# A change to a kernel

A Trainium2 kernel in Tile for eight cores. Each change is traced through the code before it is run; then its result is given, and at the end why.

## The inputs

From the reference program:

~~~python
D_MODEL = 1024
BATCH = 1
SEQ = 1024
DEPTH = 1
CHUNK = 64
D_PLE = 256
N_MIXERS = 4
D_GROUP = D_MODEL // N_MIXERS
D_MIX = N_MIXERS * D_GROUP
HEAD_DIM = 64
N_GROUP_HEADS = D_GROUP // HEAD_DIM
GMLP_BLOCK = 128
DN_CONV = 4
RW_DECAY_LORA = 64
RW_AAA_LORA = 64
RW_GATE_LORA = 128
RW_LNX_EPS = 64e-5
CONF_CONV = 31
D_FF = 256 * round(8 * D_MODEL / (3 * 256))
FFN_CONV = 3
NORM_EPS = 1e-6
LN_EPS = 1e-5
A_COLS = 2 * D_GROUP
B_COLS = 4 * D_GROUP + 2 * N_GROUP_HEADS
C_COLS = 3 * D_GROUP + RW_DECAY_LORA + RW_AAA_LORA + RW_GATE_LORA
D_COLS = 2 * D_GROUP
D_IN = A_COLS + B_COLS + C_COLS + D_COLS
kernel_name = 'hybrid_parallel_group_streaming_encoder'
_first_inputs = setup_float32
_narrow_inputs = setup_float32
~~~

The reference program's inputs, by name, type and shape, before any split over the cores:

~~~text
x: bfloat16 [1, 1024, 1024]
p: bfloat16 [1, 1, 1024, 256]
norm_mix_g: bfloat16 [1, 1024]
w_in: bfloat16 [1, 1024, 3080]
gmlp_v_g: bfloat16 [1, 256]
gmlp_v_b: bfloat16 [1, 256]
gmlp_w_s: bfloat16 [1, 4, 128, 128]
gmlp_b_s: bfloat16 [1, 4, 128]
dn_conv_w: bfloat16 [1, 4, 768]
dn_a_log: bfloat16 [1, 4]
dn_dt_bias: bfloat16 [1, 4]
dn_o_g: bfloat16 [1, 64]
rw_mu: bfloat16 [1, 1024]
rw_w0: bfloat16 [1, 256]
rw_w2: bfloat16 [1, 64, 256]
rw_a0: bfloat16 [1, 256]
rw_a2: bfloat16 [1, 64, 256]
rw_g2: bfloat16 [1, 128, 256]
rw_k_k: bfloat16 [1, 256]
rw_k_a: bfloat16 [1, 256]
rw_r_k: bfloat16 [1, 4, 64]
rw_lnx_g: bfloat16 [1, 256]
rw_lnx_b: bfloat16 [1, 256]
cf_conv_w: bfloat16 [1, 31, 256]
cf_conv_b: bfloat16 [1, 256]
cf_ln_g: bfloat16 [1, 256]
cf_ln_b: bfloat16 [1, 256]
w_out: bfloat16 [1, 1024, 1024]
norm_ffn_g: bfloat16 [1, 1024]
w_ffn_gate: bfloat16 [1, 1024, 2816]
w_ffn_up: bfloat16 [1, 1024, 2816]
ffn_conv_w: bfloat16 [1, 3, 2816]
w_ffn_down: bfloat16 [1, 2816, 1024]
norm_ple_g: bfloat16 [1, 1024]
w_ple_gate: bfloat16 [1, 1024, 1024]
w_ple_proj: bfloat16 [1, 256, 1024]
final_norm_g: bfloat16 [1024]
~~~

## The kernel

This version passes the check below. Parts that the changes do not touch are left out, as marked.

~~~python
from concourse import mybir
import concourse.bass as bass
from concourse.libnrt import PhysicalAddress, get_dma_mask_from_physical, logical_to_physical_core_id
F32 = mybir.dt.float32
BF = mybir.dt.bfloat16
U16 = mybir.dt.uint16
I32 = mybir.dt.int32
ALU = mybir.AluOpType
AF = mybir.ActivationFunctionType
GROUPS = [list(range(8))]
SHARD = ("core_a", "core_b", "hbm")
MUL, ADD, SUB, MAX = ALU.mult, ALU.add, ALU.subtract, ALU.max
def input_shard_spec():
    return {"p": (None, None, SHARD, None)}
def kernel(tc, ins, outs):
    nc = tc.nc
    V, A, G, T, SY = nc.vector, nc.scalar, nc.gpsimd, nc.tensor, nc.sync
    I = {k: v[tuple(slice(None) for _ in v.shape)] for k, v in ins.items()}
    pid = nc.partition_id()
    CA, CB, CC, CD = 0, 512, 1544, 2568
    with tc.sbuf_pool(name="res", bufs=1) as res, tc.psum_pool(name="ps", bufs=8) as psp:
        def sb(name, shape, dt=BF, pool=None, **kw):
            return (pool or res).tile(shape, dt, name=name, tag=kw.pop("tag", name), **kw)
        NB = {"R": 2, "D": 2, "F": 2, "P": 2}
        rot = [0]
        def ps(shape=(128, 512), dt=F32, g=None):
            if g is None:
                g = "RDFPRDFP"[rot[0] % 8]
                rot[0] += 1
            return psp.tile(list(shape), dt, name="ps" + g, tag="ps" + g, bufs=NB[g])
        def mm(out, lhsT, rhs, start=True, stop=True):
            T.matmul(out, lhsT, rhs, start=start, stop=stop)
        def bc(ap, n):
            return ap.unsqueeze(2).broadcast_to([ap.shape[0], ap.shape[1], n])
        def bc1(ap, n):
            return ap.unsqueeze(1).broadcast_to([ap.shape[0], n, ap.shape[1]])
        def tt(eng, out, a, b, op):
            eng.tensor_tensor(out=out, in0=a, in1=b, op=op)
        def ts(out, a, s1, s2, op0, op1=None, eng=None):
            kw = dict(op1=op1) if op1 is not None else {}
            (eng or V).tensor_scalar(out=out, in0=a, scalar1=s1, scalar2=s2, op0=op0, **kw)
        def stt(out, a, s, b, op0, op1):
            V.scalar_tensor_tensor(out=out, in0=a, scalar=s, in1=b, op0=op0, op1=op1)
        def after(ins):
            return tc.issue_after(ins)
        def last():
            return nc.cur_bb.bb.instructions[-1]
        v2 = lambda a: a.rearrange("p (a t) -> p a t", t=128)
        v4 = lambda a: a.rearrange("p (h c) -> p h c", h=4)
        wCA = sb("wCA", [128, 8, 1024], tag="CA")
        wBD = sb("wBD", [128, 8, 2056], tag="BD")
        wup = sb("wup", [128, 8, 2816], tag="U")
        wout = sb("wout", [128, 8, 1024], tag="D")
        def wcol(k, c0, n):
            if c0 < CB:
                return wBD[:, k, 1544 + c0:1544 + c0 + n]
            if c0 < CC:
                return wBD[:, k, c0 - CB:c0 - CB + n]
            if c0 < CD:
                return wCA[:, k, c0 - CC:c0 - CC + n]
            return wBD[:, k, 1032 + c0 - CD:1032 + c0 - CD + n]
# ... lines 62 to 64 left out
        fr = fr_cm.__enter__()
        def fb(name, shape, dt=BF, **kw):
            return sb(name, shape, dt, pool=fr, **kw)
        xh = fb("xh", [32, 1024], tag="c2c")
        r0 = sb("r0", [16, 128])
        r1 = sb("r1", [30, 128])
        r1b = sb("r1b", [22, 128])
        r2 = sb("r2", [128, 128])
        dtb = sb("dtb", [128, 12])
        w2_sb = sb("w2_sb", [64, 256])
        wa2 = sb("wa2", [128, 256])
        wg2 = sb("wg2", [128, 256])
        w0row = sb("w0row", [1, 256])
        cbrow = sb("cbrow", [1, 256])
        gb = sb("gb", [128, 6, 256])
        ogb = sb("ogb", [128, 64])
        wsr = sb("wsr", [128, 4, 128])
        f128 = lambda a: a.rearrange("(r c) -> r c", c=128)
        winv = I["w_in"][0].rearrange("(k p) n -> p k n", p=128)
        def ld_(eng, dst, src):
            eng.dma_start(out=dst, in_=src)
        def wload(c0, c1, w_, d0):
            for kk in (0, 4):
                ld_(SY, w_[:, kk:kk + 4, d0:d0 + c1 - c0], winv[:, kk:kk + 4, c0:c1])
        rows24 = lambda a: a.rearrange("k (r c) -> (k r) c", c=128)
        ident = sb("ident", [128, 128])
        V.memset(ident[:], 1.0)
        G.affine_select(out=ident[:], in_=ident[:], pattern=[[1, 128]], compare_op=ALU.is_equal, fill=0.0,
                        base=0, channel_multiplier=-1)
        ld_(G, r0[0:8, :], f128(I["norm_mix_g"][0]))
# ... lines 95 to 115 left out
        ld_(SY, wg2[:], I["rw_g2"][0])
        ld_(SY, r1b[0:2, :], I["rw_r_k"][0].rearrange("(a b) c -> a (b c)", b=2))
        ld_(SY, r1b[2:6, :], I["gmlp_b_s"][0])
        ld_(SY, r1b[6:14, :], f128(I["norm_ffn_g"][0]))
        ld_(SY, r1b[14:22, :], f128(I["norm_ple_g"][0]))
        ld_(SY, cbrow[:], I["cf_conv_b"])
        wload(CA, CA + 512, wBD, 1544)
        for j, n_ in enumerate(("rw_lnx_g", "rw_lnx_b", "cf_ln_g", "cf_ln_b", "gmlp_v_g", "gmlp_v_b")):
            ld_(SY, gb[:, j, :], I[n_].broadcast_to([128, 256]))
        ld_(SY, ogb[:], I["dn_o_g"].broadcast_to([128, 64]))
        ld_(SY, wsr[:], I["gmlp_w_s"][0].rearrange("h i j -> i h j"))
# ... lines 127 to 133 left out
        def warm(n, w_, m):
            pz = ps(g="F")
            for _ in range(n):
                mm(pz[:, 0:128], w_, m)
        warm(50, ident[:], ident[:])
        V.memset(dtb[:, 0:4], 0.0)
        mhalf = sb("mhalf", [128, 4], F32)
# ... lines 141 to 150 left out
        hsel = sb("hsel", [128, 2])
# ... lines 152 to 154 left out
        identp = sb("identp", [128, 64])
        V.tensor_copy(identp[0:64, :], ident[0:64, 0:64])
        V.tensor_copy(identp[64:128, :], ident[64:128, 64:128])
        def tri(t, op, st, cm, val=1.0, fill=0.0, base=0):
            V.memset(t, val)
            G.affine_select(out=t, in_=t, pattern=[[st, 128]], compare_op=op, fill=fill, base=base, channel_multiplier=cm)
# ... lines 161 to 177 left out
        def rsqrt(dst, src, n, np_=128):
            tt(G, dst, src, mhalf[0:np_, 0:n], ALU.pow)
# ... lines 180 to 182 left out
        def rstd_of(srcs, np_=128, log=True, half=False):
# ... lines 184 to 188 left out
            for n, s in enumerate(srcs):
                j = sb("sqj", [128, 512], BF)
                A.activation(j[0:np_, 0:s.shape[1]], s, AF.Square, scale=(2.0 if half else 1.0) / 32, accum_out=q[:, n:n + 1])
                if n == m - 2:
                    if m == 3:
# ... lines 194 to 196 left out
            if log:
                A.activation(q[:, 4:5], q[:, m - 1:m], AF.Ln, bias=q[:, m - 2:m - 1])
                A.activation(q[:, 3:4], q[:, 4:5], AF.Exp, scale=-0.5)
            else:
                tt(V, q[:, 4:5], q[:, m - 2:m - 1], q[:, m - 1:m], ADD)
                rsqrt(q[:, 3:4], q[:, 4:5], 1, np_)
            return q[:, 3:4]
        cv0 = sb("cv0", [128, 16], F32)
        pt = ps((128, 1024), BF, g="F")
        T.transpose(pt[:, 0:16], r0[:, :], ident[0:16, 0:16])
        V.tensor_copy(cv0[:], pt[:, 0:16])
        omu = sb("omu", [128, 8], F32)
# ... lines 209 to 216 left out
        V.bn_aggr(bah[:, 0:2], bnh[:])
        stt(bah[:, 2:3], bah[:, 0:1], bah[:, 0:1], bah[:, 1:2], MUL, ADD)
        A.activation(bah[:, 2:3], bah[:, 2:3], AF.Ln, bias=eps6[0:32, 0:1])
        A.activation(bah[:, 3:4], bah[:, 2:3], AF.Exp, scale=-0.5)
        rsh = bah[:, 3:4]
        xs = fb("xs", [128, 1024], tag="c2b")
        xsh = fb("xsh", [32, 1024], tag="c2a")
        ts(xs[:, 0:512], x_sb[:, 0:512], rs, None, MUL)
        A.activation(xs[:, 512:1024], x_sb[:, 512:1024], AF.Copy, scale=rs)
        pts = [ps((128, 8, 128), BF, g="RD"[n]) for n in range(2)]
        for k in range(8):
            T.transpose(pts[k // 4][:, k % 4, :], xs[:, k * 128:(k + 1) * 128], ident[:])
        tt(V, hnT[:, 0:4, 32:160], pts[0][:, 0:4, :], bc(cv0[:, 0:4], 128), MUL)
        for k in range(4, 8):
            A.activation(hnT[:, k, 32:160], pts[1][:, k - 4, :], AF.Copy, scale=cv0[:, k:k + 1])
        ts(rsh, rsh, flg[0:32], None, MUL)
        ts(xsh[:], xh[:], rsh, None, MUL)
        pt2 = ps((128, 1024), BF, g="F")
        p2v = pt2[:, 0:256].rearrange("p (k t) -> p k t", t=32)
        for k in range(8):
            T.transpose(p2v[:, k, :], xsh[:, k * 128:(k + 1) * 128], ident[0:32, 0:32])
        tt(V, hnT[:, :, 0:32], p2v, bc(cv0[:, 0:8], 32), MUL)
        hn_done = last()
        def proj(out, c0, t0, t1, n=128):
            for k in range(8):
                mm(out, wcol(k, c0, n), hnT[:, k, t0:t1], k == 0, k == 7)
        def projt(out, c0, n):
            for k in range(8):
                mm(out, hnT[:, k, 32:160], wcol(k, c0, n), k == 0, k == 7)
        pba = ps(g="D")
        projt(pba[:, 0:8], CB + 1024, 8)
        sm = fb("sm", [128, 96], F32)
        s4 = lambda i: sm[:, 4 * i:4 * i + 4]
# ... lines 250 to 253 left out
        tt(V, zb, pba[:, 0:8], dtb[:, 0:8], ADD)
        stt(zn, zb, -1.0, zb, MUL, ALU.min)
        A.activation(ze, zn, AF.Exp)
        A.activation(ea, dtb[:, 8:12], AF.Exp)
        A.activation(ex, ze[:, 4:8], AF.Ln, bias=1.0)
        with tc.issue_after(nc.cur_bb.bb.instructions[-1]):
            A.preload_act_table_set("exp_and_others")
        stt(gg, zb[:, 4:8], 0.0, ex, MAX, ADD)
        stt(gg, gg, -1.0, ea, MUL, MUL)
        stt(be, zb[:, 0:4], 0.0, ze[:, 0:4], ALU.is_ge, MAX)
        ts(tb, ze[:, 0:4], 1.0, None, ADD)
        V.reciprocal(tb, tb)
        tt(V, be, be, tb, MUL)
        cv1 = sb("cv1", [128, 52], F32)
        pt = ps((128, 1024), BF, g="F")
        T.transpose(pt[:, 0:30], r1[:, :], ident[0:30, 0:30])
        V.tensor_copy(cv1[:, 0:30], pt[:, 0:30])
        a0h = sb("a0h", [128, 2], F32)
        ts(a0h[:], cv1[:, 24:26], 0.5, None, MUL)
        kah = sb("kah", [128, 4], F32)
        ts(kah[:, 0:2], cv1[:, 28:30], 0.5, None, MUL)
        ts(kah[:, 2:4], cv1[:, 28:30], -0.5, 1.0, MUL, ADD)
        kks = sb("kks", [128, 2], F32)
        ts(kks[:], cv1[:, 26:28], 1.0 / 256, None, MUL)
        def diag(out, cols):
            n = out.shape[1]
            G.affine_select(out=out, in_=bc(cols, 128), pattern=[[0, n], [1, 128]], compare_op=ALU.is_equal, fill=0.0,
                            base=0, channel_multiplier=-1)
        dgd = fb("dgd", [128, 24, 128])
        diag(dgd[:], cv1[:, 0:24])
        Pm = fb("Pm", [128, 8, 128])
        order = [6, 7, 4, 5, 2, 3, 0, 1]
        def pgroup(g0, g="R"):
            gi = order[g0:g0 + 2]
            pz = ps(g=g)
            pv = pz[:, 0:258].rearrange("p (a t) -> p a t", t=129)
            for j, i in enumerate(gi):
                proj(pv[:, j, :], CC + i * 128, 31, 160)
            def mix(j):
                i = gi[j]
                tm = fb("tm%d" % (i % 2), [128, 128], F32)
                A.activation(tm[:], pv[:, j, 1:129], AF.Identity, scale=omu[:, i:i + 1])
                stt(Pm[:, i, :], pv[:, j, 0:128], cv0[:, 8 + i:9 + i], tm[:], MUL, ADD)
            mix(0)
            if g0 == 0:
                A.activation(txw[:], Pm[0:64, 6, :], AF.Tanh)
                with after(last()):
                    mix(1)
            else:
# ... lines 303 to 308 left out
        thw = fb("thw", [128, 256], F32, tag="t0")
        A.activation(thw[:], pw[:, 0:256], AF.Tanh, scale=0.5)
        ld = fb("ld", [128, 256])
        hE = 0.5 * 0.6065306597126334
# ... lines 313 to 318 left out
        A.activation(Ep[:], pc[:], AF.Exp)
        Em = fb("Em", [128, 2, 128], F32, tag="t1")
        A.activation(Em[:], pc[:, :, 0:128], AF.Exp, scale=-1.0)
        eC = fb("eC", [128, 2, 1], F32)
        A.activation(eC[:], pc[:, :, 128:129], AF.Exp, scale=-1.0)
        pG = ps(g="F")
        gh = fb("gh", [128, 2, 4])
# ... lines 326 to 343 left out
        pa = ps(g="F")
        tha = fb("tha", [128, 2, 128], F32, tag="t2")
        for j in range(2):
            mm(pa[:, j * 128:(j + 1) * 128], wa2[64:128, j * 128:(j + 1) * 128], Pm[64:128, 6, :])
            A.activation(tha[:, j, :], pa[:, j * 128:(j + 1) * 128], AF.Tanh, scale=0.5, bias=a0h[:, j:j + 1])
        kk0 = fb("kk0", [128, 2, 128], F32, tag="t3")
        kp = fb("kp", [128, 2, 128], F32, tag="t4")
# ... lines 351 to 353 left out
        sqk = fb("sqk", [128, 2, 128], tag="h0")
        A.activation(sqk[:], kk0[:], AF.Square)
        pk = ps(g="F")
        for j in range(2):
# ... lines 358 to 362 left out
        AR = fb("AR", [128, 2, 256])
        BK = fb("BK", [128, 2, 256])
        stt(AR[:, :, 0:128], kk0[:], -1.0, Ep[:, :, 128:256], MUL, MUL)
        ts(tha[:], tha[:], 0.5, 0.5, MUL, ADD)
        tt(V, kk0[:], kk0[:], tha[:], MUL)
# ... lines 368 to 373 left out
        pGm = ps((128, 4, 128), g="D")
        with after(pc_done):
            mm(pGm[:], ident[:], bc1(negm[:], 4), True, False)
        for h in range(4):
            for q in range(2):
# ... lines 379 to 386 left out
        def dn(g0, g="D"):
            pz = ps(g=g)
            pv = pz[:, 0:262].rearrange("p (a t) -> p a t", t=131)
            for j in range(2):
                proj(pv[:, j, :], CB + (g0 + j) * 128, 29, 160)
            A.copy(zq[:, g0:g0 + 2, :], pv)
            pcv = ps(g=g)
            for j in range(2):
# ... lines 395 to 397 left out
            ths = fb("ths%d" % (g0 // 2 % 2), [128, 256], F32)
            A.activation(ths[:], pcv[:, 0:256], AF.Tanh, scale=0.5)
            stt(qkv[:, g0:g0 + 2, :], v2(ths[:]), 1.0, v2(pcv[:, 0:256]), ADD, MUL)
        dn(2)
        lvm = sb("lvm", [128, 7, 128])
        with after(hn_done):
            io = sb("io", [128, 2, 128], I32)
            G.iota(io[:, 0, :], pattern=[[1, 128]], base=0, channel_multiplier=0)
# ... lines 406 to 415 left out
        sqq = fb("sqq", [128, 4, 128])
        A.activation(sqq[:, 2:4, :], qkv[:, 2:4, :], AF.Square)
        pq = ps(g="F")
        for j in (2, 3):
# ... lines 420 to 423 left out
        V.reciprocal(ck, sk)
        stt(nck, ck, -1.0, be, MUL, MUL)
        ts(ck, nck, -1.0, None, MUL)
        dn(0)
        scr = sb("scr", [128, 11264], tag="CA")
        def sv(o, n):
            return scr[:, o:o + n]
        cv2 = sb("cv2", [128, 128], F32)
        pt = ps((128, 1024), BF, g="F")
        T.transpose(pt[:, 0:128], r2[:, :], ident[:])
        V.tensor_copy(cv2[:], pt[:, 0:128])
        cvh = fb("cvh", [128, 62], F32)
# ... lines 436 to 444 left out
        def newX(li, gi):
            Xs[gi][li] = fb("X%d_%d" % (gi, li), [128, 4, 128], tag="X%d_%s" % (gi, li % 2 if li else "a"))
            G.tensor_copy(Xs[gi][li][:], bc1(ident[:], 4))
        for li in range(3):
            for gi in range(2):
                newX(li, gi)
        TTs = [v4(sv(gi * 512, 512)) for gi in range(2)]
        lvu = lvm[:].bitcast(U16)
        for gi in range(2):
            G.tensor_copy(TTs[gi], bc1(ident[:], 4))
        def half(ap, li, odd):
            b = 1 << li
            return ap.rearrange("p h (q o c) -> p h q o c", o=2, c=b)[:, :, :, odd, :]
        def full(ap, li):
            return ap.rearrange("p (h q c) -> p h q c", h=4, c=1 << li)
        Ts = [Xs[0][0][:], Xs[1][0][:]]
        def level0(gi, at):
            p1 = ps((128, 512), g="RD"[gi])
            for h in range(4):
                mm(p1[:, h * 64:h * 64 + 64].rearrange("p (q c) -> p q c", c=1), at[:, h, :], half(ident[:].unsqueeze(1), 0, 0)[:, 0])
            V.copy_predicated(half(TTs[gi], 0, 1), half(sup[:].bitcast(U16).unsqueeze(1), 0, 1)
                              .broadcast_to([128, 4, 64, 1]), half(at, 0, 1))
            V.copy_predicated(half(Ts[gi], 0, 0), half(lvu[:, 0, :].unsqueeze(1), 0, 0).broadcast_to([128, 4, 64, 1]),
                              full(p1[:, 0:256], 0))
        pAR = {}
        for h in (2, 3, 0, 1):
            o, j = (h % 2) * 64, h // 2
            pA = pAR[h] = ps(g="PR"[h // 2])
            for q in range(2):
                w_ = pA[:, q * 256:(q + 1) * 256]
                mm(w_[0:64], BK[o:o + 64, j, q * 128:q * 128 + 64], AR[o:o + 64, j, :])
                w3 = w_[64:128].rearrange("p (a t) -> p a t", t=128)
                mm(w3[:, :, 64:128], BK[o:o + 64, j, q * 128 + 64:q * 128 + 128],
                   AR[o:o + 64, j, :].rearrange("p (a t) -> p a t", t=128)[:, :, 64:128])
                mm(w3[:, :, 0:64], BK[o:o + 64, j, q * 128 + 64:q * 128 + 128], zz[o:o + 64, :].rearrange("p (a t) -> p a t", t=64))
            A.activation(Rm[:, h, 0:128], pA[:, 0:128], AF.Copy, scale=rn2[:, h:h + 1])
            if h > 1:
                V.copy_predicated(Rm[:, h, 128:512], mk3u, pA[:, 128:512])
        AT0 = Rm[:, :, 0:128]
        level0(0, AT0)
        Dm = fb("Dm", [128, 4, 256], tag="c2b")
        pAs = [ps((128, 2, 256), g="D") for _ in range(2)]
        for j in range(2):
            for hh in range(2):
                o = hh * 64
                mm(pAs[hh][:, j, 0:128], qkv[o:o + 64, 2 + j, :], qkv[o:o + 64, 2 + j, :])
        for j in range(2):
            for hh in range(2):
                o = hh * 64
                mm(pAs[hh][:, j, 128:256], qkv[o:o + 64, 2 + j, :], qkv[o:o + 64, j, :])
        fill_pe = last()
        for h in range(4):
            stt(Dm[:, h, 0:128], pAs[h % 2][:, h // 2, 0:128], nck[:, h:h + 1], Dx[:, h, :], MUL, MUL)
        AT = [AT0, Dm[:, :, 0:128]]
        level0(1, AT[1])
        for hh in range(2):
            dsl = Dx[:].rearrange("p (j b) t -> p j b t", b=2)[:, :, hh, :]
            tt(V, Dm[:].rearrange("p (j b) a -> p j b a", b=2)[:, :, hh, 128:256], pAs[hh][:, :, 128:256], dsl, MUL)
        for h in range(2):
            V.copy_predicated(Rm[:, h, 128:512], mk3u, pAR[h][:, 128:512])
        A.activation(sqq[:, 0:2, :], qkv[:, 0:2, :], AF.Square)
        fill_act = last()
        with after(fill_pe):
            dn(4, "F")
        pq2 = ps(g="F")
        for j in range(2):
            mm(pq2[:, 2 * j:2 * j + 2], sqq[:, j, :], hsel[:])
        ts(epq, pq2[:, 0:4], 4e-6, 64e-6, ADD, MUL)
        rsqrt(rnk, sk, 4)
        stt(nrmk, sk, 0.5, rnk, MUL, MUL)
        rhsR = fb("rhsR", [128, 4, 128])
        tmR = fb("tmR", [128, 3, 256])
        rhsD = fb("rhsD", [128, 4, 128])
        kdD = fb("kdD", [128, 4, 64])
        qd = fb("qd", [128, 2, 128], F32)
        def side():
            pt = ps((128, 8, 128), BF, g="F")
            for j in range(2):
                T.transpose(pt[:, j, :], AR[:, j, 0:128], ident[:])
                T.transpose(pt[:, 2 + j, :], BK[:, j, 0:128], ident[:])
                T.transpose(pt[:, 4 + j, :], BK[:, j, 128:256], ident[:])
                T.transpose(pt[:, 6 + j, :], Pm[:, 4 + j, :], ident[:])
            A.copy(rhsR[:, :, 64:128], pt[:, 0:2, :].rearrange("p a (b c) -> p (a b) c", c=64))
            A.copy(tmR[:], pt[:, 2:8, :].rearrange("p (a b) c -> p a (b c)", a=3))
            pX = ps(g="F")
            for h in range(4):
                mm(pX[:, h * 64:(h + 1) * 64], Rm[:, h, 256:384], tmR[:, 2, h * 64:(h + 1) * 64])
            A.copy(rhsR[:, :, 0:64], v4(pX[:, 0:256]))
            pt = ps((128, 8, 128), BF, g="F")
            for j in range(2):
                T.transpose(pt[:, j, :], qkv[:, 4 + j, :], ident[:])
                T.transpose(pt[:, 2 + j, :], qkv[:, 2 + j, :], ident[:])
            vT = pt[:, 0:2, :].rearrange("p a (b c) -> p (a b) c", c=64)
            kT = pt[:, 2:4, :].rearrange("p a (b c) -> p (a b) c", c=64)
            tt(V, rhsD[:, :, 0:64], vT, bc(nrmk, 64), MUL)
            tt(V, rhsD[:, :, 64:128], kT, bc(eG, 64), MUL)
            tt(V, kdD[:], kT, bc(ekd, 64), MUL)
            tt(V, qd[:], qkv[:, 0:2, :], eGb[:], MUL)
        side()
        pt = ps((128, 1024), BF, g="F")
        T.transpose(pt[:, 0:22], r1b[:, :], ident[0:22, 0:22])
        V.tensor_copy(cv1[:, 30:52], pt[:, 0:22])
        late = fb("late", [128, 3072], tag="dgd")
        o_t = late[:, 0:1024]
        oT = late[:, 1024:2048].rearrange("p (k t) -> p k t", t=128)
        hcf = fb("hcf", [128, 2, 158])
        for j in range(2):
            pz = ps(g="F")
            with after(fill_pe):
                proj(pz[:, 0:158], CD + j * 128, 2, 160)
                proj(pz[:, 256:414], CD + 256 + j * 128, 2, 160)
            thc = fb("thc", [128, 158], F32)
            A.activation(thc[:], pz[:, 256:414], AF.Tanh, scale=0.5)
            stt(hcf[:, j, :], thc[:], 1.0, pz[:, 0:158], ADD, MUL)
        pcf = ps(g="P")
        for j in range(2):
            dst = pcf[:, j * 128:(j + 1) * 128]
            mm(dst, ones_r[:], cbrow[:, j * 128:(j + 1) * 128], True, False)
            for q0, q1, d in taps[j]:
                for q in range(q0, q1):
                    mm(dst, hcf[:, j, q:q + 128], d[:, q - q0, :], False, q == 30)
        def lnorm(out, src, eps, g, b, nm, eng):
            st = fb("st" + nm, [128, 6], F32)
            ag = fb("ag" + nm, [128, 4], F32)
            V.bn_stats(st[:], src)
            V.bn_aggr(ag[:, 0:2], st[:])
            ts(ag[:, 2:3], ag[:, 1:2], eps, None, ADD)
            rsqrt(ag[:, 3:4], ag[:, 2:3], 1)
            ts(out, src, ag[:, 0:1], ag[:, 3:4], SUB, MUL)
            tt(eng, out, out, g, MUL)
            tt(eng, out, out, b, ADD)
        gh2 = late[:, 2048:2560].rearrange("p (a c) -> p a c", a=2)
        with after(fill_act):
            A.activation(gh2, gb[:, 2:4, :], AF.Copy, scale=0.5)
        hc = fb("hc", [128, 256], F32, tag="ths0")
        thh = fb("thh", [128, 256], F32, tag="ths1")
        lnorm(hc[:], pcf[:, 0:256], 1e-5, gh2[:, 0, :], gh2[:, 1, :], "c", V)
        A.activation(thh[:], hc[:], AF.Tanh)
        stt(o_t[:, 768:1024], thh[:], 1.0, hc[:], ADD, MUL)
        pt = ps((128, 8, 128), BF, g="F")
        for h in range(4):
            T.transpose(pt[:, h, :], wsr[:, h, :], ident[:])
        wsT = fb("wsT", [128, 4, 128])
        V.tensor_copy(wsT[:], pt[:, 0:4, :])
        V.memset(wsT[64:128, :, 0:64], 0.0)
        ogh = fb("ogh", [128, 64])
        ts(ogh[:], ogb[:], 0.5, None, MUL)
        sxg = fb("sxg", [128, 128])
        with after(fill_act):
            A.activation(sxg[:], Pm[:, 7, :], AF.Tanh, scale=0.5)
        ts(sxg[:], sxg[:], 0.5, 0.5, MUL, ADD)
        pg = ps(g="F")
        gC = fb("gC", [128, 256], F32)
        mm(pg[:, 0:256], sxg[:], wg2[:])
        A.copy(gC[:], pg[:, 0:256])
        bon = fb("bon", [128, 2, 128], tag="h1")
        for j in range(2):
            stt(bon[:, j, :], Pm[:, j, :], cv1[:, 30 + j:31 + j], kp[:, j, :], MUL, MUL)
        pb = ps(g="F")
        for j in range(2):
            mm(pb[:, 2 * j:2 * j + 2], bon[:, j, :], hsel[:])
        bns = s4(18)
        V.tensor_copy(bns, pb[:, 0:4])
        bv = fb("bv", [128, 256], F32)
        tt(G, v4(bv[:]), v4(tmR[:, 2, :]), bc(bns, 64), MUL)
        tt(G, bv[:], bv[:], gb[:, 1, :], ADD)
        tt(G, bv[:], bv[:], gC[:], MUL)
        tt(G, gC[:], gC[:], gb[:, 0, :], MUL)
        pz = ps(g="F")
        projt(pz[:, 0:256], CB + 768, 256)
        sg = fb("sg", [128, 256], F32)
        A.activation(sg[:], pz[:, 0:256], AF.Tanh, scale=0.5)
        stt(sg[:], sg[:], 1.0, pz[:, 0:256], ADD, MUL)
        tt(G, v4(sg[:]), v4(sg[:]), bc1(ogh[:], 4), MUL)
        pu_ = ps(g="P")
        with after(fill_pe):
            projt(pu_[:], CA, 512)
        zg = fb("zg", [128, 512], F32)
        t1 = fb("t1_", [128, 512], F32, tag="c2c")
        A.activation(t1[:], pu_[:], AF.Square)
        ts(t1[:], t1[:], 0.044715, 1.0, MUL, ADD)
        tt(V, t1[:], t1[:], pu_[:], MUL)
        A.activation(t1[:], t1[:], AF.Tanh, scale=0.7978845608028654)
        stt(zg[:], t1[:], 1.0, pu_[:], ADD, MUL)
        vn = fb("vn", [128, 256], F32)
        lnorm(vn[:], zg[:, 256:512], 4e-5, gb[:, 4, :], gb[:, 5, :], "g", V)
        vb = fb("vb", [128, 256])
        A.copy(vb[:], vn[:])
        psv = ps(g="F")
        for h in range(4):
            mm(psv[:, h * 64:(h + 1) * 64], wsT[:, h, :], vb[:, h * 64:(h + 1) * 64])
        sva = fb("sva", [128, 256], F32, tag="vn")
        tt(V, v4(sva[:]), v4(psv[:, 0:256]), bc(cv1[:, 32:36], 64), ADD)
        stt(o_t[:, 0:256], zg[:, 0:256], 0.5, sva[:], MUL, MUL)
        def otr(i0):
            pt = ps((128, 8, 128), BF, g="F")
            for j in range(2):
                T.transpose(pt[:, j, :], o_t[:, (i0 + j) * 128:(i0 + j + 1) * 128], ident[:])
            A.copy(oT[:, i0:i0 + 2, :], pt[:, 0:2, :])
            return nc.cur_bb.bb.instructions[-1]
        otr(6)
        fin_otr = otr(0)
        with after(fin_otr):
            A.preload_act_table_set("natural_log_exp_and_others")
        with tc.high_priority(offset=1200):
            for li in range(1, 7):
                for gi in range(2):
                    g = "RD"[gi]
                    if li >= 3:
                        newX(li, gi)
                    X = Xs[gi][li][:]
                    p1 = ps((128, 512), g=g)
                    for h in range(4):
                        mm(p1[:, h * 64:h * 64 + 64].rearrange("p (q c) -> p q c", c=1 << li), AT[gi][:, h, :],
                           half(Ts[gi], li, 0)[:, h])
                    mk = half(lvu[:, li, :].unsqueeze(1), li, 0)
                    V.copy_predicated(half(X, li, 0), mk.broadcast_to([128, 4, 64 >> li, 1 << li]), full(p1[:, 0:256], li))
                for gi in range(2):
                    g = "RD"[gi]
                    X = Xs[gi][li][:]
                    p2 = ps((128, 512), g=g)
                    if 0 < li < 6:
                        for h in range(4):
                            mm(p2[:, h * 64:h * 64 + 64].rearrange("p (q c) -> p q c", c=1 << li), TTs[gi][:, h, :],
                               half(X, li, 0)[:, h])
                    for h in range(4):
                        mm(p2[:, 256 + h * 64:320 + h * 64].rearrange("p (q c) -> p q c", c=1 << li), X[:, h, :],
                           half(TTs[gi], li, 1)[:, h])
                    if 0 < li < 6:
                        (V.tensor_copy if gi == 0 else A.copy)(half(Ts[gi], li, 0), full(p2[:, 0:256], li))
                    A.copy(half(TTs[gi], li, 1), full(p2[:, 256:512], li))
            uw = []
            for gi in range(2):
                pu = ps((128, 4, 128), g="RD"[gi])
                rh = rhsR if gi == 0 else rhsD
                for h in range(4):
                    mm(pu[:, h, :], TTs[gi][:, h, :], rh[:, h, :])
                u = v4(sv(2048 + gi * 512, 512))
                tt(V, u, pu[:], bc(rn2[:] if gi == 0 else ck, 128), MUL)
                uw.append(u)
            pMs = [ps((128, 2, 128), g="RD"[gi]) for gi in range(2)]
            for h in range(4):
                o, j = (h % 2) * 64, h // 2
                B_h, K_h, V_h = (tmR[:, q, h * 64:(h + 1) * 64] for q in range(3))
                mm(pMs[0][o:o + 64, j, 0:64], uw[0][:, h, 64:128], B_h)
                mm(pMs[0][o:o + 64, j, 64:128], B_h, uw[0][:, h, 0:64], True, False)
                mm(pMs[0][o:o + 64, j, 64:128], K_h, V_h, False, True)
            for h in range(4):
                o, j = (h % 2) * 64, h // 2
                mm(pMs[1][o:o + 64, j, 0:64], uw[1][:, h, 64:128], kdD[:, h, :])
                mm(pMs[1][o:o + 64, j, 64:128], kdD[:, h, :], uw[1][:, h, 0:64])
            dI = fb("dI", [128, 4, 64], F32)
            eGp = fb("eGp", [128, 2], F32)
            for o in (0, 64):
                G.tensor_copy(eGp[o:o + 64, :], eGC.rearrange("p (a b) -> p a b", b=2)[o:o + 64, :, o // 64])
            for j in range(2):
                ts(dI[:, j, :], identp[:], eC[:, j, :], None, MUL, eng=G)
                ts(dI[:, 2 + j, :], identp[:], eGp[:, j:j + 1], None, MUL, eng=G)
            MN = v4(sv(3072, 512))
            for j in range(2):
                stt(MN[:, j, 0:64], pMs[0][:, j, 0:64], eC[:, j, :], dI[:, j, :], MUL, ADD)
            A.copy(MN[:, 0:2, 64:128], pMs[0][:, :, 64:128])
            tt(V, MN[:, 2:4, 0:64], dI[:, 2:4, :], pMs[1][:, :, 0:64], SUB)
            A.copy(MN[:, 2:4, 64:128], pMs[1][:, :, 64:128])
            ev = sv(6144, 4096).rearrange("p (r f) -> p r f", r=8)
            with tc.collective(replica_groups=GROUPS, shared_outs=[ev], sems=1) as cc:
                (rsem,) = cc.sems
                cc.remote_dma_broadcast_einops(ev, MN.rearrange("p a b -> p (a b)"), remote_sem=rsem,
                                               repeat="R p f -> S p R f")
                cc.wait_inc(rsem, 16, acquire=[ev])
            Qp = v4(sv(3584, 512))
            pQ = ps((128, 4, 128), g="R")
            for gi in range(2):
# ... lines 718 to 721 left out
            tt(V, qd[:], qd[:], pQ[:, 2:4, :], SUB)
            A.copy(Qp[:, 2:4, :], qd[:])
            qr = fb("qr", [128, 2, 128], F32, tag="t3")
            tt(V, qr[:], pQ[:, 0:2, :], AR[:, :, 128:256], ADD)
# ... lines 726 to 728 left out
            G.memset(Ssel[:], 0.0)
        with tc.high_priority(offset=1200):
            Sall = sv(4096, 2048).rearrange("p (r a b) -> p r a b", a=4, b=64)
            V.memset(Sall[:, 0], 0.0)
# ... lines 733 to 742 left out
            V.tensor_copy(Ssel[0:64, :, 0:64].unsqueeze(1), Sall[0:64, bass.ds(pid, 1)])
            A.copy(Ssel[64:128, :, 64:128].unsqueeze(1), Sall[64:128, bass.ds(pid, 1)])
        pYs = []
        for gi in range(2):
# ... lines 747 to 757 left out
        pos = [ps(g="P") for n in range(2)]
        with after(last()):
            for i, k in enumerate((6, 7, 0, 1)):
                for n in range(2):
                    mm(pos[n][:], oT[:, k, :], wout[:, k, n * 512:(n + 1) * 512], i == 0, False)
        yR = fb("yR", [128, 256], F32, tag="t1")
        st4 = fb("st4", [128, 4, 6], F32)
        ag4 = fb("ag4", [128, 4, 2], F32)
# ... lines 766 to 770 left out
        A.activation(vre, ag4[:, :, 1], AF.Ln, bias=eps6[:, 1:2])
        A.activation(rsr, vre, AF.Exp, scale=-0.5)
        yD = fb("yD", [128, 256], F32, tag="t0")
        sqD = fb("sqD", [128, 256], F32, tag="e2")
        ssd, rsd = s4(19), s4(20)
        for h in range(4):
            A.activation(sqD[:, h * 64:(h + 1) * 64], pYs[1][:, h * 64:(h + 1) * 64], AF.Square, scale=0.125,
                         accum_out=ssd[:, h:h + 1])
        tt(V, ssd, ssd, epq, ADD)
        A.activation(ssd, ssd, AF.Ln)
        A.activation(rsd, ssd, AF.Exp, scale=-0.5)
        tt(V, v4(yR[:]), v4(pYs[0][:, 0:256]), bc(ag4[:, :, 0], 64), SUB)
        for h in range(4):
            A.activation(yD[:, h * 64:(h + 1) * 64], pYs[1][:, h * 64:(h + 1) * 64], AF.Copy, scale=rsd[:, h:h + 1])
        tt(V, yR[:], yR[:], gC[:], MUL)
        tt(V, v4(yR[:]), v4(yR[:]), bc(rsr, 64), MUL)
        tt(V, o_t[:, 512:768], yR[:], bv[:], ADD)
        otr(4)
        tt(V, o_t[:, 256:512], yD[:], sg[:], MUL)
        otr(2)
        PCS = [slice(0, 512), slice(512, 768), slice(768, 1024)]
# ... lines 792 to 797 left out
        ld_(SY, trig[:, 0:8], ev[0:1, 7, 0:8])
        with after(last()):
            for f0 in range(12, 22, 2):
                sl = slice(f0 * 128, (f0 + 2) * 128)
                ld_(SY, wup[:, :, sl], wuv[:, :, sl])
            wgA = sb("wgA", [128, 8, 2048], tag="BD")
            for f0 in range(0, 16, 2):
                sl = slice(f0 * 128, (f0 + 2) * 128)
                ld_(SY, wgA[:, :, sl], wgv[:, :, sl])
            wgBt = sb("wgB", [128, 11264], tag="CA")
            wgB = wgBt[:, 0:6144].rearrange("p (k n) -> p k n", k=8)
            wpj = wgBt[:, 6144:8192].rearrange("p (k n) -> p k n", k=2)
# ... lines 810 to 815 left out
        fr_cm.__exit__(None, None, None)
        with tc.sbuf_pool(name="back", bufs=1, reuse_waits="tile") as bk:
            def kb(name, shape, dt=BF, **kw):
                return sb(name, shape, dt, pool=bk, **kw)
            hs = kb("hs", [128, 1024])
# ... lines 821 to 824 left out
            def add_T(dst, gcol, base, inc, pcs, fill, **kw):
                pts = [ps((128, 8, 128), BF, g="RDF"[n]) for n in range(3)]
                for n, c in enumerate(pcs):
                    tt(V, hs[:, c], psl(inc, c), base[:, c], ADD)
                    k0, k1 = c.start // 128, c.stop // 128
                    for k in range(k0, k1):
                        T.transpose(pts[n][:, k - k0, :], hs[:, k * 128:(k + 1) * 128], ident[:])
                    tr = last()
                    if n == 0:
                        for k in range(k1):
                            A.activation(dst[:, k, :], pts[0][:, k, :], AF.Copy, scale=cv1[:, gcol + k:gcol + k + 1])
                    else:
                        tt(V, dst[:, k0:k1, :], pts[n][:, 0:k1 - k0, :], bc(cv1[:, gcol + k0:gcol + k1], 128), MUL)
                    if n == 1:
                        fill()
                ev_ = last()
                with after(ev_):
                    rs = rstd_of([hs[:, c] for c in pcs], **kw)
                    vl = [i_ for i_ in nc.cur_bb.bb.instructions if i_.engine == mybir.EngineType.DVE][-1]
                with after(vl):
                    for c in pcs:
                        tt(V, h_sb[:, c], psl(inc, c), base[:, c], ADD)
# ... lines 847 to 851 left out
            pr = ps(g="F")
            for q in range(2):
                mm(pr[:, 0:128], rhl[:, q:q + 1].broadcast_to([128, 128]), ident[:], q == 0, q == 1)
            rsb = kb("rsb", [128, 128], F32)
            A.copy(rsb[:], pr[:, 0:128])
            with after(last()):
                A.preload_act_table_set("silu_and_others")
            hst = kb("hst", [128, 8, 2])
# ... lines 860 to 863 left out
            V.memset(hev[:, 0, :], 0.0)
            with tc.collective(replica_groups=GROUPS, shared_outs=[hev[:, 1:9, :]], sems=1) as cc:
                (rsem,) = cc.sems
                cc.remote_dma_broadcast_einops(hev[:, 1:9, :], hst[:].rearrange("p a b -> p (a b)"), remote_sem=rsem,
# ... lines 868 to 870 left out
            ld_(SY, trig[:, 8:16], hev[0:1, 8, 0:8])
            with after(last()):
                for f0 in range(0, 22, 2):
                    w_ = wd[f0 // 2]
# ... lines 875 to 881 left out
            for f0 in range(0, 22, 4):
                nf = min(4, 22 - f0)
                pu = ps((128, 4, 128))
                for j, k in [(j, k) for j in range(nf) for k in range(8)]:
                    with after(tr):
                        mm(pu[:, j, :], wup[:, k, (f0 + j) * 128:(f0 + j + 1) * 128], hTu[:, k, :], k == 0, k == 7)
                tt(V, upT[:, f0:f0 + nf, :], pu[:, 0:nf, :], bc1(rsb[:], nf), MUL)
            for f0 in range(0, 22, 3):
# ... lines 890 to 901 left out
                for j in range(nf):
                    A.activation(c01[:, 0, j, :], pv[:, j, 0:128], AF.Copy, scale=w3(0, j))
                    if j < 2:
                        A.activation(c01[:, 1, j, :], pv[:, j, 1:129], AF.Copy, scale=w3(1, j))
                tt(V, c2[:, 0:nf, :], pv[:, 0:nf, 2:130], bc(cv2[:, 106 + f0:106 + f0 + nf], 128), MUL)
                n2 = min(nf, 2)
                tt(V, c01[:, 0, 0:n2, :], c01[:, 0, 0:n2, :], c01[:, 1, 0:n2, :], ADD)
                if nf == 3:
                    stt(c01[:, 0, 2, :], pv[:, 2, 1:129], w3(1, 2), c01[:, 0, 2, :], MUL, ADD)
                tt(V, c2[:, 0:nf, :], c2[:, 0:nf, :], c01[:, 0, 0:nf, :], ADD)
                A.activation(c2[:, 0:nf, :], c2[:, 0:nf, :], AF.Silu)
# ... lines 913 to 922 left out
            hsl = [slice(n * 512, (n + 1) * 512) for n in range(2)]
            pt = ps((128, 1024), BF, g="F")
            for j in range(2):
                T.transpose(pt[:, j * 128:(j + 1) * 128], p_sb[:, j * 128:(j + 1) * 128], ident[:])
            V.tensor_copy(pT, v2(pt[:, 0:256]))
            pjs = [None, None]
            def pproj():
                for n in range(2):
                    pjs[n] = ps(g="P")
                    for k in range(2):
                        mm(pjs[n][:], pT[:, k, :], wpj[:, k, hsl[n]], k == 0, k == 1)
# ... lines 934 to 939 left out
            for n in range(2):
                A.activation(pp[:, hsl[n]], pjs[n][:], AF.Copy, scale=0.5)
            for n in range(2):
                tt((V, G)[n], h_sb[:, hsl[n]], h_sb[:, hsl[n]], pp[:, hsl[n]], ADD)
            tp = tv(8192, 2048).bitcast(F32)
            for c, g in zip(PC2, "RDF"):
                pz = ps(g=g)[:, 0:c.stop - c.start]
                for k in range(8):
                    with after(tr):
                        mm(pz, hT3[:, k, :], wpg[:, k, c], k == 0, k == 7)
                A.activation(tp[:, c], pz, AF.Tanh, scale=rs)
            prev = None
            for c in PC2:
                for f in (lambda: tt(V, tp[:, c], tp[:, c], pp[:, c], MUL), lambda: tt(V, h_sb[:, c], h_sb[:, c], tp[:, c], ADD)):
                    if prev is None:
                        f()
                    else:
                        with after(prev):
                            f()
                    prev = last()
            with after(prev):
                rs = rstd_of([h_sb[:, c] for c in PC2], log=False)
                for c in PC2:
                    tt(V, hg[:, c], h_sb[:, c], fgb[:, c], MUL)
            qsl = [slice(q * 256, (q + 1) * 256) for q in range(4)]
            for q, c in enumerate(qsl):
                if q % 2:
                    A.activation(y[:, c], hg[:, c], AF.Copy, scale=rs)
                else:
                    ts(y[:, c], hg[:, c], rs, None, MUL)
            ld_(SY, outs[0][0, 0:128, :], y)
            with tc.collective(replica_groups=GROUPS, shared_outs=[fin], sems=4) as cc:
                for arm in tc.SwitchCoreId([mybir.EngineType.Pool]):
                    rank = arm.logical % 8
# ... lines 974 to 978 left out
                    for n in range(4):
# ... lines 980 to 982 left out
                        else:
                            cc.wait_inc(cc.sems[n], sum(bin(m_).count("1") for m_ in masks[1:]), acquire=[fin[:, n]])
            with tc.If(nc.sync.partition_id() == 0):
                for n in range(4):
                    SY.dma_start(out=outs[0][0, 128:1024, qsl[n]].rearrange("(q p) c -> p q c", p=128),
                                 in_=fin[:, n, 1:8, :])
~~~

## The check

Each version is built for the chip and then run in the instruction-level simulator with its race detector on. The run must end, and the outputs must be finite and agree with the reference within bounds. A version can fail by a data race, a semaphore race, a deadlock, NaN or inf, wrong values, a read of memory that it has not written, or a refusal by the build. The simulator fills memory that was never written with NaN and refuses most reads of bytes that still belong to an earlier tile. Tile gives a tile its slot at its first write; tiles of one tag take their slots in the order in which the code first writes them, while other ready work may be reordered; a deadlock over slots is found when the kernel is built.

## Change 1, to the kernel above

~~~diff
--- before.py
+++ after.py
@@ -541,15 +541,12 @@
             tt(V, kdD[:], kT, bc(ekd, 64), MUL)
             tt(V, qd[:], qkv[:, 0:2, :], eGb[:], MUL)
         side()
-        pt = ps((128, 1024), BF, g="F")
-        T.transpose(pt[:, 0:22], r1b[:, :], ident[0:22, 0:22])
-        V.tensor_copy(cv1[:, 30:52], pt[:, 0:22])
         late = fb("late", [128, 3072], tag="dgd")
         o_t = late[:, 0:1024]
         oT = late[:, 1024:2048].rearrange("p (k t) -> p k t", t=128)
         hcf = fb("hcf", [128, 2, 158])
         for j in range(2):
-            pz = ps(g="F")
+            pz = ps(g="P")
             with after(fill_pe):
                 proj(pz[:, 0:158], CD + j * 128, 2, 160)
                 proj(pz[:, 256:414], CD + 256 + j * 128, 2, 160)
@@ -576,47 +573,13 @@
         gh2 = late[:, 2048:2560].rearrange("p (a c) -> p a c", a=2)
         with after(fill_act):
             A.activation(gh2, gb[:, 2:4, :], AF.Copy, scale=0.5)
-        hc = fb("hc", [128, 256], F32, tag="ths0")
-        thh = fb("thh", [128, 256], F32, tag="ths1")
-        lnorm(hc[:], pcf[:, 0:256], 1e-5, gh2[:, 0, :], gh2[:, 1, :], "c", V)
-        A.activation(thh[:], hc[:], AF.Tanh)
-        stt(o_t[:, 768:1024], thh[:], 1.0, hc[:], ADD, MUL)
         pt = ps((128, 8, 128), BF, g="F")
         for h in range(4):
             T.transpose(pt[:, h, :], wsr[:, h, :], ident[:])
         wsT = fb("wsT", [128, 4, 128])
         V.tensor_copy(wsT[:], pt[:, 0:4, :])
         V.memset(wsT[64:128, :, 0:64], 0.0)
-        ogh = fb("ogh", [128, 64])
-        ts(ogh[:], ogb[:], 0.5, None, MUL)
-        sxg = fb("sxg", [128, 128])
-        with after(fill_act):
-            A.activation(sxg[:], Pm[:, 7, :], AF.Tanh, scale=0.5)
-        ts(sxg[:], sxg[:], 0.5, 0.5, MUL, ADD)
-        pg = ps(g="F")
-        gC = fb("gC", [128, 256], F32)
-        mm(pg[:, 0:256], sxg[:], wg2[:])
-        A.copy(gC[:], pg[:, 0:256])
-        bon = fb("bon", [128, 2, 128], tag="h1")
-        for j in range(2):
-            stt(bon[:, j, :], Pm[:, j, :], cv1[:, 30 + j:31 + j], kp[:, j, :], MUL, MUL)
-        pb = ps(g="F")
-        for j in range(2):
-            mm(pb[:, 2 * j:2 * j + 2], bon[:, j, :], hsel[:])
-        bns = s4(18)
-        V.tensor_copy(bns, pb[:, 0:4])
-        bv = fb("bv", [128, 256], F32)
-        tt(G, v4(bv[:]), v4(tmR[:, 2, :]), bc(bns, 64), MUL)
-        tt(G, bv[:], bv[:], gb[:, 1, :], ADD)
-        tt(G, bv[:], bv[:], gC[:], MUL)
-        tt(G, gC[:], gC[:], gb[:, 0, :], MUL)
-        pz = ps(g="F")
-        projt(pz[:, 0:256], CB + 768, 256)
-        sg = fb("sg", [128, 256], F32)
-        A.activation(sg[:], pz[:, 0:256], AF.Tanh, scale=0.5)
-        stt(sg[:], sg[:], 1.0, pz[:, 0:256], ADD, MUL)
-        tt(G, v4(sg[:]), v4(sg[:]), bc1(ogh[:], 4), MUL)
-        pu_ = ps(g="P")
+        pu_ = ps(g="F")
         with after(fill_pe):
             projt(pu_[:], CA, 512)
         zg = fb("zg", [128, 512], F32)
@@ -636,6 +599,43 @@
         sva = fb("sva", [128, 256], F32, tag="vn")
         tt(V, v4(sva[:]), v4(psv[:, 0:256]), bc(cv1[:, 32:36], 64), ADD)
         stt(o_t[:, 0:256], zg[:, 0:256], 0.5, sva[:], MUL, MUL)
+        pt = ps((128, 1024), BF, g="F")
+        T.transpose(pt[:, 0:22], r1b[:, :], ident[0:22, 0:22])
+        V.tensor_copy(cv1[:, 30:52], pt[:, 0:22])
+        ogh = fb("ogh", [128, 64])
+        ts(ogh[:], ogb[:], 0.5, None, MUL)
+        sxg = fb("sxg", [128, 128])
+        with after(fill_act):
+            A.activation(sxg[:], Pm[:, 7, :], AF.Tanh, scale=0.5)
+        ts(sxg[:], sxg[:], 0.5, 0.5, MUL, ADD)
+        pg = ps(g="F")
+        gC = fb("gC", [128, 256], F32)
+        mm(pg[:, 0:256], sxg[:], wg2[:])
+        A.copy(gC[:], pg[:, 0:256])
+        bon = fb("bon", [128, 2, 128], tag="h1")
+        for j in range(2):
+            stt(bon[:, j, :], Pm[:, j, :], cv1[:, 30 + j:31 + j], kp[:, j, :], MUL, MUL)
+        pb = ps(g="F")
+        for j in range(2):
+            mm(pb[:, 2 * j:2 * j + 2], bon[:, j, :], hsel[:])
+        bns = s4(18)
+        V.tensor_copy(bns, pb[:, 0:4])
+        bv = fb("bv", [128, 256], F32)
+        tt(G, v4(bv[:]), v4(tmR[:, 2, :]), bc(bns, 64), MUL)
+        tt(G, bv[:], bv[:], gb[:, 1, :], ADD)
+        tt(G, bv[:], bv[:], gC[:], MUL)
+        tt(G, gC[:], gC[:], gb[:, 0, :], MUL)
+        pz = ps(g="F")
+        projt(pz[:, 0:256], CB + 768, 256)
+        sg = fb("sg", [128, 256], F32)
+        A.activation(sg[:], pz[:, 0:256], AF.Tanh, scale=0.5)
+        stt(sg[:], sg[:], 1.0, pz[:, 0:256], ADD, MUL)
+        tt(G, v4(sg[:]), v4(sg[:]), bc1(ogh[:], 4), MUL)
+        hc = fb("hc", [128, 256], F32, tag="ths0")
+        thh = fb("thh", [128, 256], F32, tag="ths1")
+        lnorm(hc[:], pcf[:, 0:256], 1e-5, gh2[:, 0, :], gh2[:, 1, :], "c", V)
+        A.activation(thh[:], hc[:], AF.Tanh)
+        stt(o_t[:, 768:1024], thh[:], 1.0, hc[:], ADD, MUL)
         def otr(i0):
             pt = ps((128, 8, 128), BF, g="F")
             for j in range(2):
~~~

### Trace

1. The hunks in diff order.
- Hunk 1a: the transpose of `r1b` (tile `pt`, tag psF) and `V.tensor_copy(cv1[:, 30:52], pt[:, 0:22])` leave the place right after `side()`.
- Hunk 1b: the two `pz` tiles that feed `hcf` go from tag psF to psP.
- Hunk 2: the `hc`/`thh` block and the `ogh` to `sg` block (`sxg`, `pg`, `gC`, `bon`, `pb`, `bns`, `bv`, `pz`) leave; `pu_` goes from psP to psF.
- Hunk 3: after `stt(o_t[:, 0:256], ...)` come the `cv1[:, 30:52]` fill, the `ogh` to `sg` block, then the `hc`/`thh` block. No operand inside the moved blocks changes.

2. Tag psP, two slots. Does the third tile starve? The last earlier users are `pAR[0]` and `pAR[1]`, since `"PR"[h // 2]` gives P for h = 0, 1. Both are last read by the `V.copy_predicated(Rm[:, h, 128:512], ...)` loop for h in range(2), ahead of this region. Then `pz` j=0 takes slot 0 and `pz` j=1 slot 1. `pcf` needs a slot back: `stt(hcf[:, 0, :], thc[:], 1.0, pz[:, 0:158], ADD, MUL)` is the last reader of the first `pz`, and depends on no later P tile. `pcf` starts after it. The next printed P tiles are the two `pos`, written after `lnorm(hc...)`, the only reader of `pcf`. No cycle in the printed lines.

3. Tag psF, two slots. Sequence now: `side()` tiles, `wsr` transposes, `pu_`, `psv`, the `r1b` `pt`, `pg`, `pb`, `pz`, then the `otr` tiles. `pu_` is last read by `stt(zg[:], t1[:], 1.0, pu_[:], ADD, MUL)`. Its producers `hnT`, `wcol` do not depend on later F tiles. `psv` is second live at most and is released by the `sva` add. Each later tile has its reader in the next few lines.

4. Matmul extents: `pz` columns 0:158 and 256:414 lie within 512 fp32, one bank, as does `pu_[:]` with 512. The bank size is unchanged by the tag.

5. SBUF tags. `hc` (ths0) and `thh` (ths1) follow `dn(4, "F")`, which used ths0; its reader is the `stt` into `qkv`. `sva` shares tag vn with `vn`, whose last reader is `A.copy(vb[:], vn[:])`. Neither order changes. `bon` (h1) shares its tag with no other tile. `late` gets its first write from `gh2`, as before.

6. Now the moved fill against its readers. Who reads `cv1[:, 30:52]`? `r1b` rows give its columns: rows 0:2 `rw_r_k` to columns 30:32, rows 2:6 `gmlp_b_s` to 32:36, rows 6:14 to 36:44, rows 14:22 to 44:52.
- `bon` reads `cv1[:, 30 + j:31 + j]`, columns 30 and 31; it now follows the fill. Closed.
- `add_T` reads `gcol` columns much later. Closed.
- `tt(V, v4(sva[:]), v4(psv[:, 0:256]), bc(cv1[:, 32:36], 64), ADD)` reads columns 32:36. That line stays where it was, and the fill is inserted after the next line. Is there another writer of 32:36 ahead of it?

7. The printed writer of the tile before that point is `V.tensor_copy(cv1[:, 0:30], pt[:, 0:30])`, covering columns 0 to 29. The later uses `cv1[:, 24:26]`, `26:28`, `28:30`, `0:24` are reads. The tile is `sb("cv1", [128, 52], F32)` with its own tag in `res`, so no other name supplies the bytes. Columns 32:36 therefore hold nothing when the `sva` add is traced.

8. Could the scheduler place the fill first? Dependencies follow trace order: the `sva` read precedes the `tensor_copy` write of the same bytes, so the relation is write-after-read and the copy waits for the add. Both also sit on VectorE. The order is fixed in the wrong direction on every schedule.

9. Consequence: 4 fp32 columns on 128 partitions are read before any write. Their NaN fill would pass into `sva`, into `o_t[:, 0:256]`, through `otr(0)` into `oT[:, 0:2, :]`, and into `pos`.

10. Remaining places. `otr(6)` reads `o_t[:, 768:1024]`, written by the moved `stt` just before it. `gC`, `bv`, `sg` are read only by the `yR`/`yD` lines later. `tmR` is ready from `side()`. `ogh` precedes the `sg` multiply. All close.

11. Weighing: slots and tags hold in the printed code. The one fault is certain: `bc(cv1[:, 32:36], 64)` is consumed before `cv1[:, 30:52]` is filled. The forecast is a read of memory never written; the NaN on the way is the same event seen one step later.

Verdict before the run: it reads memory that it has not written, or goes out of bounds (chance of passing: 3 in 100).

### Result

The version read memory that it had not written, or went out of bounds.

~~~text
concourse.bass_interp.WorkerFailure: Worker process crashed during simulation: 3 (exit code 1)
Worker 3 raised RuntimeError: Attempt to read data for sbuf tensor cv1_357 (id: 53) accessed memory that's uninitialized
~~~

## Trying a fix

Steps 6 to 8 found this fault. `cv1_357` in worker 3's message is the tile `cv1`; the message gives no columns, but 32:36, read by the `sva` add before the moved fill of 30:52, are the ones those steps name.

~~~diff
--- before.py
+++ after.py
@@ -594,4 +594,7 @@
         vb = fb("vb", [128, 256])
         A.copy(vb[:], vn[:])
+        pt = ps((128, 1024), BF, g="F")
+        T.transpose(pt[:, 0:22], r1b[:, :], ident[0:22, 0:22])
+        V.tensor_copy(cv1[:, 30:52], pt[:, 0:22])
         psv = ps(g="F")
         for h in range(4):
@@ -600,7 +603,4 @@
         tt(V, v4(sva[:]), v4(psv[:, 0:256]), bc(cv1[:, 32:36], 64), ADD)
         stt(o_t[:, 0:256], zg[:, 0:256], 0.5, sva[:], MUL, MUL)
-        pt = ps((128, 1024), BF, g="F")
-        T.transpose(pt[:, 0:22], r1b[:, :], ident[0:22, 0:22])
-        V.tensor_copy(cv1[:, 30:52], pt[:, 0:22])
         ogh = fb("ogh", [128, 64])
         ts(ogh[:], ogb[:], 0.5, None, MUL)
~~~

The fill now precedes the `sva` add, `bon` and `add_T`, so each reads written columns. In psF the order becomes `pu_`, `pt`, `psv`: `pt` needs only the slot of the `wsr` transposes, and `psv` that of `pu_`, read last by the `zg` line. Neither release depends on a later tile. The psP moves and the reordered blocks stay. The remaining risk is a second fault in left-out lines that the first one hid. Chance of passing: 93 in 100.

The patched version passed the check.

The pass confirms that the early fill cures the read and that the psP and psF moves and the reordered blocks build and run together; the patched version was not run on a chip. It gives up only the late place of the `cv1[:, 30:52]` fill; right after `side()` is another place before the read. "`psv` that of `pu_`" is too narrow: `psv` can also take the slot of `pt` once its copy is done.

## Why change 1 failed

The rule comes from the check's text: a version can fail by a read of memory that it has not written, and the `sva` add's read of `cv1[:, 32:36]` is one. Dependencies follow the order in which the code traces the accesses, so a fill traced after its reader can only wait for it.

In the passing kernel the same `sva` line was protected by the fill standing right after `side()`.

On a chip the add would take whatever those bytes held in place of the bias, so the output would be harmed; not run.

The trace in hindsight. Steps 6 to 8 decided it. The row counts recount correctly: 2, 4, 8 and 8 rows make 22, columns 30 to 51.

Step 10 is false in "`gC`, `bv`, `sg` are read only by the `yR`/`yD` lines later": inside the moved block `tt(G, bv[:], bv[:], gC[:], MUL)` also reads `gC` and `bv`, and all three are updated in place. This does not touch the finding.

The NaN path of step 9 never ran, since the read was refused. Steps 2 and 3 rested on printed P and F tiles only; the failing version itself reached the simulator, so its build found no deadlock over slots, and the patched version, with the same tag changes, passes.

To carry over. When a block that fills several column ranges of a shared constant tile is moved later, list every reader of each range, including lines that the diff leaves in place, and check that each still follows the fill.
